# A change to a kernel

A Trainium2 kernel in Tile. Each change is traced through the code before it is run; then its result is given, and at the end why.

## The inputs

From the reference program:

~~~python
D_MODEL = 1024
BATCH = 1
SEQ = 256
DEPTH = 1
DEC_BATCH = 1
DEC_SEQ = 2048
PAST_LEN = 512
GRID_W = 64
MIX_W = D_MODEL
GROUP_W = MIX_W // 4
N_IN_BLOCKS = 10
D_FF = 4 * D_MODEL
EPS = 1e-6
F_MIN = 1e-30
ADA_CHUNKS = 6
CONV_K = 31
CONV_PAD = CONV_K // 2
GM_CHUNK = 128
GM_HEADS = 4
GM_HD = GROUP_W // GM_HEADS
HG_HEADS = 4
HG_DK = GROUP_W // HG_HEADS
HG_CHUNK = 64
S5_IN = 16
S5_GROUPS = GROUP_W // S5_IN
S5_P = 64
POS_BASE = 10000.0
kernel_name = 'hybrid_diffusion_ctx_prefix_step'
_first_inputs = setup_inputs
_narrow_inputs = setup_inputs
~~~

The reference program's inputs, by name, type and shape:

~~~text
x_prompt: float32 [1, 256, 1024]
x_sample: float32 [1, 2048, 1024]
state_hgrn: float32 [1, 1, 2, 4, 64, 64]
state_s5_re: float32 [1, 1, 2, 16, 64]
state_s5_im: float32 [1, 1, 2, 16, 64]
c: float32 [1, 1024]
c_ctx: float32 [1024]
norm1_g: float32 [1, 1024]
norm2_g: float32 [1, 1024]
ada_w: float32 [1, 1024, 6144]
ada_b: float32 [1, 6144]
w_in: float32 [1, 1024, 2560]
conv_w: float32 [1, 31, 256]
conv_b: float32 [1, 256]
conv_ln_g: float32 [1, 256]
conv_ln_b: float32 [1, 256]
gmlp_norm_g: float32 [1, 256]
gmlp_ws: float32 [1, 4, 128, 128]
gmlp_bs: float32 [1, 4, 128]
hgrn_lb_logits: float32 [2, 1, 256]
hgrn_norm_g: float32 [1, 256]
s5_a_re: float32 [1, 2, 16, 64]
s5_a_im: float32 [1, 2, 16, 64]
s5_log_dt: float32 [1, 2, 16]
s5_b_re: float32 [1, 2, 16, 64, 16]
s5_b_im: float32 [1, 2, 16, 64, 16]
s5_c_re: float32 [1, 2, 16, 16, 64]
s5_c_im: float32 [1, 2, 16, 16, 64]
s5_d: float32 [1, 256]
s5_glu_w: float32 [1, 256, 256]
s5_glu_b: float32 [1, 256]
w_out: float32 [1, 1024, 1024]
mlp_w1: float32 [1, 1024, 4096]
mlp_w2: float32 [1, 4096, 1024]
final_norm_g: float32 [1024]
~~~

## The kernel

This version passes the check below. Parts that the changes do not touch are left out, as marked.

~~~python
import math
from contextlib import ExitStack
import numpy as np
import concourse.bass as bass
import concourse.tile as tile
from concourse import mybir
from concourse._compat import with_exitstack
F32 = mybir.dt.float32
F32R = mybir.dt.float32r
I32 = mybir.dt.int32
AF = mybir.ActivationFunctionType
ALU = mybir.AluOpType
AX = mybir.AxisListType
PSUM = bass.MemoryType.PSUM
DRAM = bass.MemoryType.DRAM
D_MODEL = 1024
GW = 256
GRID_W = 64
EPS = 1e-6
F_MIN = 1e-30
CONV_K = 31
PAD = 15
HEADS = 4
DK = 64
S5G = 16
S5L = 8
CTX = 256
LAT = 2048
TOK = CTX + LAT
JC = CTX // S5L
JL = LAT // S5L
J = JC + JL
CH = 128
NCH = TOK // CH
TWO_PI = 2.0 * math.pi
BLOCKS = [(0, 256, 0)] + [(256 + 512 * i, 512, 1) for i in range(4)]
DEFER = (1, 3)
AHEAD = 2
X0 = 3132
ROT = ((0, 1, 2, 3), (0, 1))
P1_ORDER = [1, 2, 3, 4, 0]
class Carve:
    def __init__(self, tile_):
        self.t, self.end, self.tags, self.n = tile_, 0, {}, {}
    def tile(self, shape, dt, tag, name, bufs=1):
        size = int(np.prod(shape[1:]))
        if tag not in self.tags:
            self.tags[tag] = (self.end, size)
            self.end += size * bufs
        at, most = self.tags[tag]
        i = self.n[tag] = (self.n.get(tag, -1) + 1) % bufs
        assert size <= most and self.end <= self.t.shape[1]
        v = self.t[:, at + i * most:at + i * most + size]
        if len(shape) > 2:
            v = v.rearrange("p (a b) -> p a b", a=shape[1])
        return v
@with_exitstack
def trunk_kernel(ctx, tc, I, O):
    nc = tc.nc
    V, A, G, PE, SP = nc.vector, nc.scalar, nc.gpsimd, nc.tensor, nc.sync
    dram = ctx.enter_context(tc.tile_pool(name="dram", bufs=1, space=DRAM))
    cst = ctx.enter_context(tc.tile_pool(name="cst", bufs=1))
    wts = ctx.enter_context(tc.tile_pool(name="wts", bufs=1))
    act = ctx.enter_context(tc.tile_pool(name="act", bufs=1))
    psums = {}
    uid = [0]
    def nm(s):
        uid[0] += 1
        return f"{s}_{uid[0]}"
    def pg():
        return psums["g"].tile([128, 512], F32, tag="pg", name=nm("pg"))
    def pa():
        return psums["a"].tile([128, 512], F32, tag="pa", name=nm("pa"))
    def pb():
        return psums["b"].tile([128, 512], F32, tag="pb", name=nm("pb"))
    def pdd():
        return psums["d"].tile([128, 512], F32, tag="pd", name=nm("pd"))
    def psc():
        return psums["s"].tile([128, 1024], F32, tag="ps", name=nm("psc"))
    def f32(ap):
        return ap.bitcast(F32)
    def const(name, shape, src, dt=F32, pool=None, q=None):
        t = (pool or cst).tile(shape, dt, tag=name, name=name)
        (q or SP).dma_start(t, src)
        return t
    s5p = cst.tile([128, 3, 16], F32, tag="s5p", name="s5p")
# ... lines 87 to 92 left out
    ident = const("ident", [128, 128], I["ident"], q=A)
    ones = cst.tile([128, 128], F32, tag="ones", name="ones")
    V.memset(ones, 1.0)
    hones = cst.tile([128, 128], F32, tag="hones", name="hones")
# ... lines 97 to 99 left out
    hind = cst.tile([128, 2], F32, tag="hind", name="hind")
    V.tensor_copy(hind, hones[:, 0:128:64])
    epsb = cst.tile([128, 1], F32, tag="epsb", name="epsb")
    V.memset(epsb, EPS)
    lb = cst.tile([128, 4], F32, tag="lb", name="lb")
    omlb = cst.tile([128, 4], F32, tag="omlb", name="omlb")
    lbt = cst.tile([128, 4], F32, tag="lbt", name="lbt")
    def lower_bounds():
        V.tensor_tensor(lb, lbl, lbl, ALU.subtract)
        A.activation(lb, lb, AF.Exp)
        V.reciprocal(lbt, lb)
        V.tensor_tensor(lb, lb, lbt, ALU.mult)
        V.tensor_tensor(lb, lb, lb, ALU.subtract)
        V.tensor_scalar(omlb, lb, -1.0, 1.0, ALU.mult, ALU.add)
    nlo = [0]
    def wtile():
        return wts.tile([128, 2, 1024], F32R, tag="whl", name=nm("whl"), bufs=4)
    def split_unit(raw, pool_only, w=1024, every=3, t=None):
        t = t or wtile()
        hi, lo = t[:, 0, :], t[:, 1, :]
        A.activation(hi[:, :w], raw[:, :w], AF.Copy)
        nlo[0] += 1
        if pool_only or nlo[0] % every == 0:
            for h_ in (slice(0, 512), slice(512, w)):
                G.tensor_tensor(lo[:, h_], raw[:, h_], f32(hi[:, h_]), ALU.subtract)
        else:
            V.tensor_tensor(lo[:, :w], raw[:, :w], f32(hi[:, :w]), ALU.subtract)
        return hi, lo
    def load_unit(src, pool_only=True, every=3):
        raw = wts.tile([128, 1024], F32, tag="wraw", name=nm("wraw"), bufs=3)
        SP.dma_start(raw, src)
        return split_unit(raw, pool_only, every=every)
    kept = {}
    def kept_unit(name, i, pool_only=True, every=3, keep=True):
        t = wtile()
        if (name, i) in kept:
            SP.dma_start(f32(t), f32(kept[name, i]))
            return t[:, 0, :], t[:, 1, :]
        raw = wts.tile([128, 1024], F32, tag="wraw", name=nm("wraw"), bufs=3)
        SP.dma_start(raw, I[name][i])
        split_unit(raw, pool_only, every=every, t=t)
        kept[name, i] = dt_(f"{name}_hl{i}", [128, 2, 1024], F32R)
        SP.dma_start(f32(kept[name, i]), f32(t))
        return t[:, 0, :], t[:, 1, :]
    def gemm_cm(ps, n, unit, hs, ts=None):
        ts = ts or slice(0, n)
        hi, lo = unit
        for k in range(8):
            wh, wl = hi[:, k * 128:(k + 1) * 128], lo[:, k * 128:(k + 1) * 128]
            xh, xl = hs[k]
            PE.matmul(ps[:, :n], wh, xh[:, ts], start=k == 0, stop=False)
            PE.matmul(ps[:, :n], wh, xl[:, ts], start=False, stop=False)
            PE.matmul(ps[:, :n], wl, xh[:, ts], start=False, stop=k == 7)
    csil = cst.tile([128, 8, 2], F32, tag="csil", name="csil")
    A.activation(csil, cond, AF.Sigmoid)
    V.tensor_tensor(csil, csil, cond, ALU.mult)
    adaT = cst.tile([128, 48, 2], F32, tag="adaT", name="adaT")
    gs1 = cst.tile([128, 2, 8], F32, tag="gs1", name="gs1")
    gs2 = cst.tile([128, 2, 8], F32, tag="gs2", name="gs2")
    def dt_(name, shape, dt=F32):
        return dram.tile(shape, dt, tag=name, name=name)
    NB = len(BLOCKS)
    hD = [dt_(f"hD{b}", [2, 128, 8, BLOCKS[b][1]], F32R) for b in range(NB)]
    mixD = [dt_(f"mixD{b}", [128, 8, BLOCKS[b][1]]) for b in range(NB)]
    qD = [dt_(f"qD{b}", [128, 4, BLOCKS[b][1]]) for b in range(NB)]
# ... lines 165 to 172 left out
    def xblock(pool, b, bufs=1, w=None, halves=1, engs=None, pos=False):
        t0, n, _ = BLOCKS[b]
        x8 = pool.tile([128, 8, w or n], F32, tag="x8", name=nm("x8"), bufs=bufs)
# ... lines 176 to 192 left out
    def rms_rstd(pool, x8, n, eng=None, ps=None, cols=False):
        acc = None
        for k in range(8):
            sq = pool.tile([128, x8.shape[2]], F32, tag="sq", name=nm("sq"), bufs=2)
# ... lines 197 to 201 left out
        ps = ps or pa()
# ... lines 203 to 206 left out
    def rstd_sums(sq, n, ps, heads=1):
        ind = hind if heads > 1 else ones[:, 0:1]
        for i in range(n // 128):
            PE.matmul(ps[:, i * heads:(i + 1) * heads], sq[:, i * 128:(i + 1) * 128], ind, start=True, stop=True)
    def rstd_rows(n, scale, ps, heads=1, in_place=False, sums=None):
        m = n // 128
        r = act.tile([128, 8], F32, tag="rcol", name=nm("rcol"), bufs=2)[:, :m * heads]
# ... lines 214 to 222 left out
        rstd = act.tile([128, 512], F32, tag="rstd", name=nm("rstd"), bufs=2)
        A.activation(rstd[:, :n], ps[:, :n], AF.Copy)
        return rstd
    def rstd_cols(sq, n, scale, ps, heads=1, in_place=False):
        rstd_sums(sq, n, ps, heads=heads)
        return rstd_rows(n, scale, ps, heads, in_place)
    def rstd_of(ps, n, scale, in_place=False):
        A.activation(ps[:, :n], ps[:, :n], AF.Sqrt, bias=epsb, scale=scale)
        rstd = ps if in_place else act.tile([128, 512], F32, tag="rstd", name=nm("rstd"), bufs=2)
        V.reciprocal(rstd[:, :n], ps[:, :n])
        return rstd
    def hl(pool, w=512):
        hi = pool.tile([128, w], F32R, tag="hi", name=nm("hi"))
        lo = pool.tile([128, w], F32R, tag="lo", name=nm("lo"))
        return hi, lo
    def modulate1(pool, hpool, x8, n, rstd, gain, shift, k, w=512, t=None):
        if t is None:
            t = pool.tile([128, w], F32, tag="hm", name=nm("hm"), bufs=2)
        V.scalar_tensor_tensor(t[:, :n], x8[:, k, :n], gain[:, k:k + 1], rstd[:, :n], ALU.mult, ALU.mult)
        hi, lo = hl(hpool, w)
        A.activation(hi[:, :n], t[:, :n], AF.Identity, bias=shift[:, k:k + 1])
        V.scalar_tensor_tensor(lo[:, :n], t[:, :n], shift[:, k:k + 1], f32(hi[:, :n]), ALU.add, ALU.subtract)
        return hi, lo
    def modulate(pool, hpool, x8, n, rstd, gain, shift, w=512, hms=None):
        return [modulate1(pool, hpool, x8, n, rstd, gain, shift, k, w, hms and hms[k % 2]) for k in range(8)]
    rt8 = cst.tile([128, 16], F32, tag="rt8", name="rt8")
    def s5_pack(pk):
        cut = lambda o, k: pk[:, 16 * o:16 * o + 16 * k]
        pw = {q: (cut(2 + i, 1), cut(3 + i, 1)) for i, q in ((0, 1), (2, 2), (4, 4))}
        pb = [cut(8 + 16 * i, 16).rearrange("p (g n) -> p g n", g=16) for i in range(2)]
        pc = [cut(40 + 16 * i, 16).rearrange("p (g n) -> p g n", g=16) for i in range(2)]
        return cut(0, 1), cut(1, 1), pw, pb, pc
    def cmul(eng, o, a, b, tmp):
        eng.tensor_tensor(o[0], a[0], b[0], ALU.mult)
        eng.tensor_tensor(tmp, a[1], b[1], ALU.mult)
        eng.tensor_tensor(o[0], o[0], tmp, ALU.subtract)
        eng.tensor_tensor(o[1], a[0], b[1], ALU.mult)
        eng.tensor_tensor(tmp, a[1], b[0], ALU.mult)
        eng.tensor_tensor(o[1], o[1], tmp, ALU.add)
    def s5_small(sp):
        def sm(tag, shape=(128, 16)):
            return sp.tile(list(shape), F32, tag=tag, name=nm(tag))
# ... lines 265 to 267 left out
        def tt(o, a, b, op):
            V.tensor_tensor(o, a, b, op)
# ... lines 270 to 288 left out
        MAGIC = 12582912.0
# ... lines 290 to 292 left out
        def reduce_angle(r, th, kk):
            V.tensor_scalar(kk, th, 1.0 / TWO_PI, MAGIC, ALU.mult, ALU.add)
            V.tensor_scalar(kk, kk, MAGIC, None, ALU.subtract)
            V.scalar_tensor_tensor(r, kk, -C1, th, ALU.mult, ALU.add)
            V.scalar_tensor_tensor(r, kk, -C2, r, ALU.mult, ALU.add)
            V.scalar_tensor_tensor(r, kk, -C3, r, ALU.mult, ALU.add)
            V.tensor_scalar(r, r, 3.1415925, -3.1415925, ALU.min, ALU.max)
        def sincos(si, co, cm1, r):
            A.activation(si, r, AF.Sin)
            A.activation(cm1, r, AF.Sin, scale=0.5)
            V.scalar_tensor_tensor(cm1, cm1, -2.0, cm1, ALU.mult, ALU.mult)
            V.tensor_scalar(co, cm1, 1.0, None, ALU.add)
# ... lines 305 to 330 left out
        def csq(o, a):
            tt(o[0], a[0], a[0], ALU.mult)
            tt(t1, a[1], a[1], ALU.mult)
            tt(o[0], o[0], t1, ALU.subtract)
            V.scalar_tensor_tensor(o[1], a[0], 2.0, a[1], ALU.mult, ALU.mult)
# ... lines 336 to 342 left out
        for t_, off, one in ((pb, 0, (u8r.unsqueeze(2), u8i.unsqueeze(2))),
                             (pc, 1, (pb[0][:, :, 15:16], pb[1][:, :, 15:16]))):
# ... lines 345 to 355 left out
    def s5_tables(sp, scr, small):
        def sm(tag, shape=(128, 16)):
            return sp.tile(list(shape), F32, tag=tag, name=nm(tag))
# ... lines 359 to 383 left out
        def cm(o, a, br, bi, g_, n):
            t = [sm(x, (128, 512))[:, :2 * g_ * n].rearrange("p (r g n) -> p r g n", r=2, n=n) for x in ("tA", "tB")]
            for t_, b_ in zip(t, (br, bi)):
                V.tensor_tensor(t_, a, b_.unsqueeze(1).unsqueeze(3).to_broadcast([128, 2, g_, n]), ALU.mult)
            V.tensor_tensor(o[:, 0], t[0][:, 0], t[1][:, 1], ALU.subtract)
            V.tensor_tensor(o[:, 1], t[0][:, 1], t[1][:, 0], ALU.add)
        for q in range(4):
# ... lines 391 to 403 left out
            for ri in range(2):
# ... lines 405 to 407 left out
                ps = psums["t" if q < 2 else "u"].tile([128, 512], F32, tag="pt", name=nm("pt"))
# ... lines 409 to 426 left out
            ps = psums["t" if q < 2 else "u"].tile([128, 512], F32, tag="pt", name=nm("pt"))
# ... lines 428 to 438 left out
    def s5_kernels():
        for s in range(8):
            SP.dma_start(tabD[:, 16 * s:16 * s + 16, 0:128].rearrange("g c f -> c g f"),
                         kdD[:, :, 7 - s:15 - s, :].rearrange("c g d o -> c g (d o)"))
    def ada_late(ap_):
        c32 = cond32(ap_)
        for q in range(16):
            aws = []
            for r in range(2):
                aw = ap_.tile([128, 4, 256], F32, tag="awt", name=nm("awt"), bufs=2)
# ... lines 449 to 455 left out
    tot = cst.tile([128, 4, NCH], F32, tag="tot", name="tot")
    def pass1_save(b, hs):
        n = BLOCKS[b][1]
        if b != P1_ORDER[-1]:
            for k in range(8):
                SP.dma_start(f32(hD[b][0, :, k, :]), f32(hs[k][0][:, :n]))
                SP.dma_start(f32(hD[b][1, :, k, :]), f32(hs[k][1][:, :n]))
    def pass1_h(b, xp, hp, pre):
        t0, n, c = BLOCKS[b]
        x8, rstd = pre
        hs = modulate(xp, hp, x8, n, rstd, gs1[:, c, :], adaT[:, 0:8, c])
        pass1_save(b, hs)
        return hs
    def pass1_x(b, xp):
        x8 = xblock(xp, b, w=512, halves=4)
        return x8, rms_rstd(xp, x8, BLOCKS[b][1], V)
    def gemm_tm(ps, w, xs, wh, wl, first, last):
        xh, xl = xs
        PE.matmul(ps[:, :w], xh, wh, start=first, stop=False)
        PE.matmul(ps[:, :w], xl, wh, start=False, stop=False)
        PE.matmul(ps[:, :w], xh, wl, start=False, stop=last)
    def t_out(b, i, ps, vt, p1):
        A.activation(vt[:, i, :], ps[:, 0:256], AF.Copy)
        st = p1.tile([128, 256], F32, tag="st", name=nm("st"), bufs=2)
        A.activation(st, ps[:, 256:512], AF.Copy)
        r0 = BLOCKS[b][0] + i * 128
        dst = s5uD[0][r0:r0 + 128, :] if b == 0 else s5uD[1][r0 - CTX:r0 - CTX + 128, :]
        SP.dma_start(dst, st)
    def vt_tile(p1):
        return p1.tile([128, 4, 256], F32, tag="vt", name=nm("vt"), bufs=2)
    def q_out(b, ps, p1):
        n = BLOCKS[b][1]
        qn = p1.tile([128, 512], F32, tag="qn", name=nm("qn"))
        A.activation(qn[:, :n], ps[:, :n], AF.Sigmoid)
        V.tensor_tensor(qn[:, :n], ps[:, :n], qn[:, :n], ALU.mult)
        return qn
    def f_tile(p1):
        return p1.tile([128, 1024], F32, tag="f", name=nm("f"), bufs=2)
    def f_out(b, h, ps, f):
        n = BLOCKS[b][1]
        v = f[:, (h % 2) * n:(h % 2 + 1) * n]
        A.activation(v, ps[:, :n], AF.Sigmoid)
        A.activation(v, v, AF.Identity, bias=lb[:, h:h + 1], scale=omlb[:, h:h + 1])
    def pass1_t(b, hs, p1):
        us = [kept_unit("w_p1t", i) for i in range(4)]
        vt = vt_tile(p1)
        for i in range(BLOCKS[b][1] // CH):
            ps = pg()
            for k in range(8):
                wh, wl = (x[:, (k % 2) * 512:(k % 2) * 512 + 512] for x in us[k // 2])
                gemm_tm(ps, 512, [x[:, i * 128:(i + 1) * 128] for x in hs[k]], wh, wl, k == 0, k == 7)
            t_out(b, i, ps, vt, p1)
        return vt
    def pass1_g(b, pair, hs, p1):
        n = BLOCKS[b][1]
        ps = pg()
        gemm_cm(ps, n, kept_unit("w_p1c", 3 * pair), hs)
        qn = q_out(b, ps, p1)
        f = f_tile(p1)
        for hh in range(2):
            ps = pg()
            gemm_cm(ps, n, kept_unit("w_p1c", 3 * pair + 1 + hh), hs)
            f_out(b, 2 * pair + hh, ps, f)
        return qn, f
    def cond32(rpool):
        c32 = rpool.tile([128, 8, 32], F32, tag="c32", name=nm("c32"))
        G.memset(c32, 0.0)
        G.tensor_copy(c32[:, :, 0:2], csil)
        return c32
    def ada_unit(pt, aws, c32, rpool, blocks):
        for r in range(2):
            for j in range(4):
                PE.matmul(pt[32 * j:32 * j + 32, 0:256], c32[:, 4 * r + j, :], aws[r][:, j, :],
                          start=r == 0, stop=r == 1)
        row = rpool.tile([128, 256], F32, tag="row", name=nm("row"))
        A.activation(row, pt[:, 0:256], AF.Copy)
        for j in range(2):
            PE.matmul(pt[:, 256 + 2 * j:258 + 2 * j], row[:, j * 128:(j + 1) * 128], sel, start=True, stop=True)
        V.tensor_tensor(adaT[:, blocks, :], pt[:, 256:260].rearrange("p (j c) -> p j c", j=2),
                        adab[:, blocks].unsqueeze(2).to_broadcast([128, 2, 2]), ALU.add)
    def first_block(b, adap, xp, hp, p1):
# ... lines 537 to 539 left out
        def load(k):
            aw = adap.tile([128, 8, 256], F32, tag="aw", name=nm("aw"), bufs=2)
            SP.dma_start(aw, I["ada_w0"][k])
            raw = wts.tile([128, 1024], F32, tag="wraw", name=nm("wraw"), bufs=3)
            SP.dma_start(raw[:, 0:512], I["w_p1t"][k // 2][:, (k % 2) * 512:(k % 2) * 512 + 512])
            SP.dma_start(raw[:, 512:w].rearrange("p (u f) -> p u f", u=2),
                         I["w_p1c"][0:2, :, k * 128:(k + 1) * 128].rearrange("u p f -> p u f"))
            return aw, raw
# ... lines 548 to 551 left out
        ps = pg()
        for k in range(0, 8, 2):
            sq = [xp.tile([128, 512], F32, tag=tag, name=nm("sq"), bufs=2) for tag in ("sq", "hm")]
# ... lines 555 to 561 left out
        hs, ws_ = [], []
        def ready(k):
            aw, raw = loads[k]
            ada_unit(pa(), (aw[:, 0:4], aw[:, 4:8]), c32, adap, slice(k, k + 9, 8))
            V.scalar_tensor_tensor(gs1[:, :, k], adaT[:, 8 + k, :], 1.0, n1g[:, k:k + 1].to_broadcast([128, 2]),
                                   ALU.add, ALU.mult)
            hs.append(modulate1(xp, hp, x8, n, rstd, gs1[:, c, :], adaT[:, 0:8, c], k))
            ws_.append(split_unit(raw, True, w))
        ready(0)
        for k in range(8):
# ... lines 572 to 574 left out
            if k == 0:
                pts = [psums["w"].tile([128, 512], F32, tag="pw", name=nm("pw")) for _ in range(m - 1)] + [pg()]
# ... lines 577 to 580 left out
            for i in range(2):
                ws = slice(512 + 128 * i, 640 + 128 * i)
                PE.matmul(pcs[i][:, :n], hi[:, ws], hs[k][0][:, :n], start=k == 0, stop=False)
                PE.matmul(pcs[i][:, :n], hi[:, ws], hs[k][1][:, :n], start=False, stop=False)
                PE.matmul(pcs[i][:, :n], lo[:, ws], hs[k][0][:, :n], start=False, stop=k == 7)
            if k + 4 < 8:
                loads.append(load(k + 4))
        state0.append((b, pts, pcs, hs, p1))
    state0 = []
    def first_out():
        b, pts, pcs, hs, p1 = state0[0]
        m, n = len(pts), BLOCKS[b][1]
        pass1_save(b, hs)
        vt = vt_tile(p1)
        qn = q_out(b, pcs[0], p1)
        f = f_tile(p1)
        f_out(b, 0, pcs[1], f)
        for i in (m - 1,) + tuple(range(m - 1)):
            t_out(b, i, pts[i], vt, p1)
        ps = pg()
        gemm_cm(ps, n, kept_unit("w_p1c", 2), hs)
        f_out(b, 1, ps, f)
        first.extend((hs, vt, (qn, f)))
    first = []
    def hgrn_local(b, pair, qn, f, vt, p1, qz, Sx, masks_):
        t0, n, c = BLOCKS[b]
        n2 = 2 * n
        m = n // CH
        m2 = 2 * m
        c0 = t0 // CH
        def w(tag):
            return p1.tile([128, 1024], F32, tag=tag, name=nm(tag), bufs=2)
        kt, q, at = w("kt"), w("q"), w("at")
        f = f[:, :n2]
        for hh in range(2):
            for d in range(2):
                SP.dma_start(q[64 * d:64 * d + 64, hh * n:(hh + 1) * n], qn[hh * 64:hh * 64 + 64, :n])
        G.tensor_scalar(kt[:, :n2], f, -1.0, 1.0, ALU.mult, ALU.add)
        V.tensor_scalar(f, f, F_MIN, None, ALU.max)
        sc = psc()
        for i in range(m2):
            s_ = slice(i * 128, i * 128 + 128)
            PE.matmul(sc[:, s_], kt[:, s_], q[:, s_], start=True, stop=True)
        V.tensor_tensor(q[:, :n2], q[:, :n2], f, ALU.mult)
        A.activation(at[:, :n2], sc[:, :n2], AF.Copy)
        yield
        tcur = f
        tnx = p1.tile([128, 768], F32, tag="tnx", name=nm("tnx"), bufs=2)
        a3 = at[:, :n2].rearrange("p (m t) -> p m t", t=128)
        for lv in range(7):
            cs = 1 << lv
            mm = n2 // (2 * cs)
            def v4(t, lo_, hi_, half):
                return t[lo_:hi_, :n2].rearrange("p (m two c) -> p m two c", two=2, c=cs)[:, :, half, :]
            tv = tcur.rearrange("p (m two) -> p m two", two=2)
            def tb(lo_, hi_, half):
                return tv[lo_:hi_, :, half:half + 1].to_broadcast([64, mm, cs])
            if lv < len(qz):
                z = qz[lv]
            else:
                z = p1.tile([128, 1024], F32, tag="qzr", name=nm("qzr"), bufs=2)
                G.memset(v4(z, 0, 64, 0), 0.0)
                G.memset(v4(z, 64, 128, 1), 0.0)
            A.activation(v4(z, 0, 64, 1), v4(q, 0, 64, 1), AF.Copy)
            A.activation(v4(z, 64, 128, 0), v4(q, 64, 128, 0), AF.Copy)
            sc = psc()
            hm = mm // 2
            for hh in range(2):
                for i in range(hh * m, hh * m + m):
                    s_ = slice(i * 128, i * 128 + 128)
                    PE.matmul(sc[:, s_], kt[:, s_], z[:, s_], start=True, stop=True)
                hs_ = slice(hh * hm, hh * hm + hm)
                for eng, lo_, hi_, half in ((V, 0, 64, 0), (G, 64, 128, 1)):
                    kv = v4(kt, lo_, hi_, half)[:, hs_, :]
                    eng.tensor_tensor(kv, kv, tb(lo_, hi_, 1 - half)[:, hs_, :], ALU.mult)
            V.tensor_tensor(v4(q, 0, 64, 1), v4(q, 0, 64, 1), tb(0, 64, 0), ALU.mult)
            V.tensor_tensor(v4(q, 64, 128, 0), v4(q, 64, 128, 0), tb(64, 128, 1), ALU.mult)
            if lv == 6:
                V.tensor_tensor(tot[:, 2 * pair:2 * pair + 2, c0:c0 + m],
                                tv[:, :, 0].rearrange("p (h m) -> p h m", h=2),
                                tv[:, :, 1].rearrange("p (h m) -> p h m", h=2), ALU.mult)
            else:
                nxt = tnx[:, 512 * (lv % 2):512 * (lv % 2) + mm]
                V.tensor_tensor(nxt, tv[:, :, 0], tv[:, :, 1], ALU.mult)
                tcur = nxt
            s3 = sc[:, :n2].rearrange("p (m t) -> p m t", t=128)
            if lv >= 5:
                for o_ in range(0, 128, cs):
                    x_ = o_ ^ cs
                    A.activation(a3[o_:o_ + cs, :, x_:x_ + cs], s3[o_:o_ + cs, :, x_:x_ + cs], AF.Copy)
            else:
                V.copy_predicated(a3, masks_[:, lv, :].unsqueeze(1).to_broadcast([128, m2, 128]), s3)
            yield
        SP.dma_start(qD[b][:, 2 * pair:2 * pair + 2, :], q[:, :n2].rearrange("p (h t) -> p h t", h=2))
        pt = psc()
        for i in range(m2):
            PE.transpose(pt[:, i * 128:i * 128 + 128], kt[:, i * 128:i * 128 + 128], ident)
        A.activation(kt[:, :n2], pt[:, :n2], AF.Copy)
        po = psc()
        for i in range(m):
            for hh in range(2):
                h = 2 * pair + hh
                PE.matmul(po[hh * 64:hh * 64 + 64, i * 128:i * 128 + 128], vt[:, i, h * 64:h * 64 + 64],
                          at[:, hh * n + i * 128:hh * n + i * 128 + 128], start=True, stop=True)
        ol = at
        A.activation(ol[:, :n], po[:, :n], AF.Copy)
        SP.dma_start(oD[b][:, pair, :], ol[:, :n])
        for hh in range(2):
            h = 2 * pair + hh
            for i in range(m):
                o_ = 512 + (hh * m + i) * 64
                PE.matmul(po[:, o_:o_ + 64], kt[:, hh * n + i * 128:hh * n + i * 128 + 128],
                          vt[:, i, h * 64:h * 64 + 64], start=True, stop=True)
        pd = po[:, 512:512 + m2 * 64].rearrange("p (h m v) -> p h m v", h=2, v=64)
        St, i0 = (Sx[0], 0) if b == 0 else (Sx[1], c0 - CTX // CH)
        A.activation(St[0:64, 2 * pair:2 * pair + 2, i0 + 2:i0 + 2 + m, :], pd[0:64], AF.Copy)
        A.activation(St[64:128, 2 * pair:2 * pair + 2, i0:i0 + m, :], pd[64:128], AF.Copy)
        yield
    def hgrn_states(Sx):
        for seg, (St, k) in enumerate(zip(Sx, (CTX // CH, LAT // CH))):
            base = 0 if seg == 0 else CTX // CH
# ... lines 702 to 719 left out
    def s5_io(sp):
        s0 = sp.tile([128, 2, 16], F32, tag="s0", name="s0")
        SP.dma_start(s0[:, 0, :], I["state_s5_re"])
        SP.dma_start(s0[:, 1, :], I["state_s5_im"])
        return s0
    def s5_ctx(sp, phc, rtc):
        def w(tag):
            return sp.tile([128, 16, JC], F32, tag=tag, name=nm(tag))
        u = w("u")
        pu = pdd()
        for q in range(4):
            zc = sp.tile([JC, 8, 64], F32, tag="zc", name=nm("zc"), bufs=2)
            SP.dma_start(zc, s5uD[0][:, 64 * q:64 * q + 64].rearrange("(j s) c -> j s c", s=8))
            uc = sp.tile([JC, 4, 128], F32, tag="uc", name=nm("uc"))
# ... lines 734 to 740 left out
        for q in range(4):
            ta = sp.tile([128, 4, 256], F32, tag="ta", name=nm("ta"), bufs=2)
# ... lines 743 to 753 left out
        yield
        def rot(eng, a):
            m = [w(f"m{i}") for i in range(4)]
            for o, x, y_ in ((m[0], a[0], phc[0]), (m[1], a[1], phc[1]), (m[2], a[1], phc[0]), (m[3], a[0], phc[1])):
                eng.tensor_tensor(o, x, y_, ALU.mult)
            return m
# ... lines 760 to 768 left out
        hh = [w("dr"), w("di")]
        so = sp.tile([128, 2, 16], F32, tag="so", name="so")
# ... lines 771 to 781 left out
        py = pdd()
        for q in range(4):
            tb = sp.tile([128, 4, 384], F32, tag="tb", name=nm("tb"), bufs=2)
# ... lines 785 to 790 left out
        for qh in range(2):
            yc = sp.tile([128, 4, 256], F32, tag="ta", name=nm("yc"), bufs=2)
# ... lines 793 to 800 left out
    def s5_lat(sp, s0):
        pk = sp.tile([128, 72 * 16], F32, tag="pk", name="pk2")
        SP.dma_start(pk, smD)
        _, _, _, pb, pc = s5_pack(pk)
        for q in range(4):
            cs = slice(64 * q, 64 * q + 64)
            zl = sp.tile([128, 2, 8, 64], F32, tag="zl", name=nm("zl"))
            for a in range(2):
                SP.dma_start(zl[:, a], s5uD[1][1024 * a:1024 * a + 1024, cs].rearrange("(j s) c -> j s c", s=8))
            ul = sp.tile([128, 2, 4, 128], F32, tag="ul", name=nm("ul"))
# ... lines 811 to 813 left out
            yl = sp.tile([128, 2, 8, 64], F32, tag="yl", name=nm("yl"))
            for gq in range(4):
                g = 4 * q + gq
                def w(tag, bufs=2):
                    return sp.tile([128, JL], F32, tag=tag, name=nm(tag), bufs=bufs)
                tab = sp.tile([128, 640], F32, tag="tab", name=nm("tab"), bufs=2)
                SP.dma_start(tab, tabD[g])
                ph = sp.tile([128, 2, JL], F32, tag="ph", name=nm("ph"), bufs=2)
                v = [ph[:, ri, :].rearrange("p (a b) -> p a b", a=16) for ri in range(2)]
                cmul(G, v, [x[:, g, :].unsqueeze(1).to_broadcast([128, 16, 16]) for x in pb],
                     [x[:, g, :].unsqueeze(2).to_broadcast([128, 16, 16]) for x in pc],
                     sp.tile([128, 16, 16], F32, tag="tC", name=nm("tC")))
# ... lines 826 to 834 left out
                d2 = sp.tile([128, 2, JL], F32, tag="d", name=nm("d"), bufs=2)
# ... lines 836 to 839 left out
                def rot(a, dve):
                    m = [w(f"m{i}", 1 if i < 3 else 2) for i in range(4)]
                    for i, (x, y_) in enumerate(((0, pr), (1, pi), (1, pr), (0, pi))):
                        (V if i in dve else G).tensor_tensor(m[i], a[:, x, :], y_, ALU.mult)
                    return m
# ... lines 845 to 847 left out
                gg = sp.tile([128, 2, JL], F32, tag="d", name=nm("gg"), bufs=2)
# ... lines 849 to 852 left out
                hh = sp.tile([128, 2, JL], F32, tag="hh", name=nm("hh"), bufs=2)
# ... lines 854 to 870 left out
    def s5_out(b, sp):
        t0, n, _ = BLOCKS[b]
        yt = sp.tile([128, n // 128, 256], F32, tag="ytk", name=nm("ytk"))
        src = s5yD[0] if b == 0 else s5yD[1][t0 - CTX:t0 - CTX + n]
        SP.dma_start(yt[:, :n // 128, :], src.rearrange("(i p) c -> p i c", p=128))
        yc = []
        for hf in range(2):
# ... lines 878 to 880 left out
            y = sp.tile([128, n], F32, tag=f"yo{hf}", name=nm("yo"))
            A.activation(y[:, :n], ps[:, :n], AF.Copy)
            t = sp.tile([128, n], F32, tag="gt", name=nm("gt"))
# ... lines 884 to 890 left out
        for hf in range(2):
# ... lines 892 to 894 left out
            sg = sp.tile([128, n], F32, tag="gt", name=nm("sgd"))
# ... lines 896 to 898 left out
    def pass2(b, p2, hp, hs, Sx, gates, gmg, gmw, gmb):
# ... lines 900 to 909 left out
        def w(tag, bufs=1):
            return p2.tile([128, 512], F32, tag=tag, name=nm(tag), bufs=bufs)
        for i in range(2):
            pgate = pg()
            gemm_cm(pgate, n, kept_unit("w_p2c", 2 + i, False, 2), hs)
            sg = w("ws", 2)
            A.activation(sg[:, :n], pgate[:, :n], AF.Sigmoid)
            pv = pg()
            gemm_cm(pv, n, kept_unit("w_p2c", i, False, 2), hs)
            u = w("uv", 2)
            V.tensor_tensor(u[:, :n], pv[:, :n], sg[:, :n], ALU.mult)
            SP.dma_start(uD[b][:, i, :], u[:, :n])
            yield
        us = [kept_unit("w_p2t", i, False, 2) for i in range(2)]
        vraw = p2.tile([128, 4, 256], F32, tag="vraw", name=nm("vraw"), bufs=1)
        sr = p2.tile([128, 8], F32, tag="sr", name=nm("sr"))
        ssq, rs = sr[:, 0:4], sr[:, 4:8]
        for i in range(m):
            ps = pg()
            for k in range(8):
                hi, lo = us[k // 4]
                wh, wl = (x[:, (k % 4) * 256:(k % 4) * 256 + 256] for x in (hi, lo))
                xh, xl = (x[:, i * 128:(i + 1) * 128] for x in hs[k])
                PE.matmul(ps[:, :256], xh, wh, start=k == 0, stop=False)
                PE.matmul(ps[:, :256], xl, wh, start=False, stop=False)
                PE.matmul(ps[:, :256], xh, wl, start=False, stop=k == 7)
            A.activation(vraw[:, i, :], ps[:, :256], AF.Copy)
            A.activation(ps[:, :256], ps[:, :256], AF.Square, accum_out=ssq[:, i:i + 1])
# ... lines 938 to 940 left out
        for i in range(m):
            V.scalar_tensor_tensor(vraw[:, i, :], vraw[:, i, :], rs[:, i:i + 1], gmg, ALU.mult, ALU.mult)
        for pair in range(2):
            pu = pg()
            gemm_cm(pu, n, kept_unit("w_p2c", 4 + pair, False, 2), hs)
# ... lines 946 to 960 left out
        for pair in range(2):
# ... lines 962 to 968 left out
    def hgrn_out(b, pair, p2, sg, Sx):
# ... lines 970 to 972 left out
        def w(tag, bufs=1):
            return p2.tile([128, 512], F32, tag=tag, name=nm(tag), bufs=bufs)
# ... lines 975 to 978 left out
        for hh in range(2):
# ... lines 980 to 993 left out
    def conv(b, p2):
        t0, n, c = BLOCKS[b]
        u2 = p2.tile([128, 2, n + 2 * PAD], F32, tag="u2", name=nm("u2"), bufs=1)
# ... lines 997 to 1005 left out
        def w(tag, bufs=1):
            return p2.tile([128, n], F32, tag=tag, name=nm(tag), bufs=bufs)
# ... lines 1008 to 1016 left out
        ps = pb()
# ... lines 1018 to 1023 left out
        ps = pb()
# ... lines 1025 to 1033 left out
    def tmp(p3, n):
        return p3.tile([128, n], F32, tag="t", name=nm("t"), bufs=4)
# ... lines 1036 to 1052 left out
        return x8, rms_rstd(sqp or p3, x8, n, V if sqp else G, cols=b == 0)
    def mlp_in(b, x8, rstd, p3, hp, hms=None):
        n, c = BLOCKS[b][1:]
        return modulate(p3, hp, x8, n, rstd, gs2[:, c, :], adaT[:, 24:32, c], n, hms)
# ... lines 1057 to 1071 left out
    def mlp_down(b, quart, fs, x8, tick, os=range(8), ts=None):
        t0, n, c = BLOCKS[b]
        ts = ts or slice(0, n)
        n = ts.stop - ts.start
        for o in os:
            ps = pg()
            gemm_cm(ps, n, load_unit(I["mlp_w2"][o, quart], False, 2 if ts.start or n < BLOCKS[b][1] else 3), fs, ts)
            V.scalar_tensor_tensor(x8[:, o, ts], ps[:, :n], adaT[:, 40 + o, c:c + 1], x8[:, o, ts],
                                   ALU.mult, ALU.add)
            tick()
    def final(b, x8, p3, ts=None):
        t0 = BLOCKS[b][0]
        ts = ts or slice(0, BLOCKS[b][1])
        n = ts.stop - ts.start
        xs = x8[:, :, ts]
        rstd = rms_rstd(p3, xs, n, V if b == NB - 1 else G)
        for o in range(8):
            eng = V
            eng.scalar_tensor_tensor(xs[:, o, :], xs[:, o, :], fng[:, o:o + 1], rstd[:, :n], ALU.mult, ALU.mult)
            (A if b == NB - 1 and o % 2 else SP).dma_start(
                O["yT"][o * 128:(o + 1) * 128, t0 + ts.start:t0 + ts.stop], xs[:, o, :])
    p3_bufs = {256: 1, 512: 2}
    posr = cst.tile([128, 4, 32], F32, tag="posr", name="posr")
    posc = cst.tile([128, 4, 64], F32, tag="posc", name="posc")
    n2g = cst.tile([128, 8], F32, tag="n2g", name="n2g")
    fng = cst.tile([128, 8], F32, tag="fng", name="fng")
    cvw = cst.tile([128, 2, 31], F32, tag="cvw", name="cvw")
    cvb = cst.tile([128, 2], F32, tag="cvb", name="cvb")
    lng = cst.tile([128, 2], F32, tag="lng", name="lng")
    lnb = cst.tile([128, 2], F32, tag="lnb", name="lnb")
    hgg = cst.tile([128, 2], F32, tag="hgg", name="hgg")
    glub = cst.tile([128, 2], F32, tag="glub", name="glub")
    def more_consts():
        for t, src in ((n2g, I["norm2_g"]),
                       (fng, I["final_norm_g"]),
                       (cvw, I["conv_w"]),
                       (cvb, I["conv_b"]),
                       (lng, I["conv_ln_g"]),
                       (lnb, I["conv_ln_b"]),
                       (hgg, I["hgrn_norm_g"]),
                       (glub, I["s5_glu_b"])):
            SP.dma_start(t, src)
    def pool(stack, name, bufs=1, side="left"):
        return stack.enter_context(tc.tile_pool(name=name, bufs=bufs, side=side))
    def psum(stack, **banks):
        for key, n in banks.items():
            psums[key] = stack.enter_context(tc.tile_pool(name=nm("ps" + key), bufs=n, space=PSUM))
    def run(gen):
        for _ in gen:
            pass
    def step(gen, k=1):
        for _ in range(k):
            next(gen, None)
    psum(ctx, g=3, a=1)
    e2 = ExitStack()
    spool = pool(e2, "spool", side="right")
    scr = spool.tile([128, 2, 2304], F32, tag="Sl", name="scr")
    hp = None
    with ExitStack() as e1:
# ... lines 1131 to 1135 left out
        with ExitStack() as ea:
            psum(ea, w=3)
            adap = pool(ea, "adap")
            hp = pool(e2, "hp", 8, side="right")
            ex = ExitStack()
            xp = pool(ex, "xp", side="right")
            start = first_block(P1_ORDER[0], adap, xp, hp, p1a)
            step(start, 1)
            small = s5_small(s5s)
# ... lines 1145 to 1148 left out
        hs, vt, gates = first
# ... lines 1150 to 1154 left out
        Sx = [spool.tile([128, 4, 4, 64], F32, tag="Sc", name="Sc"),
              spool.tile([128, 4, LAT // CH + 2, 64], F32, tag="Sl", name="Sl")]
        pre = pass1_x(P1_ORDER[1], xp)
        state = [hs, vt, pre]
        def prep(i):
            b, pair = P1_ORDER[i // 2], i % 2
            if i == 0:
                g_ = gates
            else:
                if pair == 0:
                    state[1] = pass1_t(b, state[0], p1a)
                g_ = pass1_g(b, pair, state[0], p1a)
            vt = state[1]
            if pair == 1 and i // 2 + 1 < NB:
                state[0] = pass1_h(P1_ORDER[i // 2 + 1], xp, hp, state[2])
                if i // 2 + 2 < NB:
                    state[2] = pass1_x(P1_ORDER[i // 2 + 2], xp)
                else:
                    ex.close()
            return g_ + (vt,)
        ready = [prep(0), prep(1)]
        p1 = pool(e1, "p1")
        masks_ = const("masks", [128, 5, 128], I["masks"], I32, p1, SP)
        qz = [p1.tile([128, 1024], F32, tag=f"qz{lv}", name=f"qz{lv}") for lv in range(3)]
        for z in qz:
            G.memset(z, 0.0)
        prev = None
        for i in range(2 * NB):
            cur = hgrn_local(P1_ORDER[i // 2], i % 2, *ready[i], p1, qz, Sx, masks_)
            for _ in range(5):
                step(cur)
                if prev:
                    step(prev)
            prev = cur
            if i == 0:
                s5_kernels()
            if i + 2 < 2 * NB:
                ready.append(prep(i + 2))
        run(prev)
        hs = state[0]
        p2 = pool(e2, "p2", side="right")
        gm = [const("gmg", [128, 256], I["gmlp_norm_g"], F32, p2, SP),
              const("gmw", [128, 4, 128], I["gmlp_ws"], F32, p2, SP),
              const("gmb", [128, 2, 128], I["gmlp_bs"], F32, p2, SP)]
        def all2():
            gates = []
            for b in P1_ORDER[-1:] + P1_ORDER[:-1]:
                for i, _ in enumerate(pass2(b, p2, hp, hs if b == P1_ORDER[-1] else None, Sx, gates, *gm)):
                    if i in DEFER and b != P1_ORDER[-1]:
                        hgrn_out(*gates.pop(0))
                    yield
            for g_ in gates:
                hgrn_out(*g_)
# ... lines 1208 to 1211 left out
    def x0():
        return Carve(x0p.tile([128, X0], F32, tag="x0", name=nm("x0")))
    gluw = lcst.tile([128, 2, 256], F32, tag="gluw", name="gluw")
# ... lines 1215 to 1218 left out
    phc = sk.tile([128, 2, 16, JC], F32, tag="phc", name="phc")
    SP.dma_start(phc.rearrange("p r g j -> p (r g j)"), phcD)
    phc = [phc[:, 0], phc[:, 1]]
    rtc = sk.tile([128, 16, JC], F32, tag="rtc", name="rtc")
# ... lines 1223 to 1226 left out
    def s5_all():
        cv0 = so0 = x0()
        with ExitStack() as e:
            yield from s5_ctx(pool(e, "s5c"), phc, rtc)
        SP.dma_start(gluw, I["s5_glu_w"])
        s5_out(0, so0)
        yield
        conv(0, cv0)
        yield
        with ExitStack() as e:
            yield from s5_lat(pool(e, "s5l"), s0)
# ... lines 1238 to 1249 left out
    def tick():
        nt[0] += 1
        if nt[0] % 3 == 0:
            step(s5)
            step(late)
    def none():
        pass
    class Sq:
        def tile(self, shape, dt, tag, name, bufs):
            return p2.tile([128, 512], F32, tag="uv", name=name, bufs=2)
# ... lines 1260 to 1265 left out
    hms = cv1.tile([128, 2, 512 + 2 * PAD], F32, tag="u2", name="hms")
# ... lines 1267 to 1309 left out
def _layout(x):
    f = np.float32
    c = {}
    A = lambda n: np.asarray(x[n])
# ... lines 1314 to 1316 left out
    def chan(v, k):
        return v.reshape(k, 128).T
# ... lines 1319 to 1326 left out
    def unit(cols):
        return cols.reshape(8, 128, 128).transpose(1, 0, 2).reshape(128, 1024)
    av, ag, gu, gv, hq, hi, hg, hff, hfb, su = (w[:, i] for i in range(10))
    half = lambda v, i: v[:, i * 128:(i + 1) * 128]
# ... lines 1331 to 1359 left out
    c["sel"] = np.tile(np.eye(32, 2, dtype=f), (4, 1))
    s, t = np.arange(128)[:, None], np.arange(128)[None, :]
    lv = np.zeros((128, 128), np.int32)
# ... lines 1363 to 1366 left out
    def table(n):
        a = np.arange(n, dtype=f)[:, None] * freq
        v = np.concatenate([np.sin(a), np.cos(a)], 1).T
        return v.reshape(4, 128, n).transpose(1, 0, 2)
# ... lines 1371 to 1373 left out
_OUTS = {"yT": (1024, TOK), "hgrn": (128, 4, 64), "s5_re": (128, 16), "s5_im": (128, 16)}
def kernel(**inputs):
# ... lines 1376 to 1379 left out
    arrays, I, O = {}, {}, {}
    for name, a in laid.items():
        arrays[f"in_{name}_dram"] = a
        I[name] = nc.dram_tensor(f"in_{name}_dram", a.shape, mybir.dt.from_np(a.dtype), kind="ExternalInput").ap()
    for name, shape in _OUTS.items():
        O[name] = nc.dram_tensor(f"out_{name}_dram", shape, F32, kind="ExternalOutput").ap()
# ... lines 1386 to 1395 left out
~~~

## The check

Each version is built for the chip and then run in the instruction-level simulator with its race detector on. The run must end, and the outputs must be finite and agree with the reference within bounds. A version can fail by a data race, a semaphore race, a deadlock, NaN or inf, wrong values, a read of memory that it has not written, or a refusal by the build. The simulator fills memory that was never written with NaN and refuses most reads of bytes that still belong to an earlier tile. Tile gives a tile its slot at its first write; tiles of one tag take their slots in the order in which the code first writes them, while other ready work may be reordered; a deadlock over slots is found when the kernel is built.

## Change 1, to the kernel above

~~~diff
--- before.py
+++ after.py
@@ -483,18 +483,26 @@
         SP.dma_start(dst, st)
     def vt_tile(p1):
         return p1.tile([128, 4, 256], F32, tag="vt", name=nm("vt"), bufs=2)
+    def chunks(t, lo_, hi_, a, e):
+        return t[lo_:hi_, a:e].rearrange("p (m t) -> p m t", t=CH)
+    def turn(t, lo_, hi_, a, e):
+        return chunks(t, lo_, hi_, a, e)[:, :, ::-1]
     def q_out(b, ps, p1):
         n = BLOCKS[b][1]
         qn = p1.tile([128, 512], F32, tag="qn", name=nm("qn"))
         A.activation(qn[:, :n], ps[:, :n], AF.Sigmoid)
         V.tensor_tensor(qn[:, :n], ps[:, :n], qn[:, :n], ALU.mult)
-        return qn
+        qr = p1.tile([128, 512], F32, tag="qr", name=nm("qr"))
+        A.activation(turn(qr, 0, 128, 0, n), chunks(qn, 0, 128, 0, n), AF.Copy)
+        return qn, qr
     def f_tile(p1):
         return p1.tile([128, 1024], F32, tag="f", name=nm("f"), bufs=2)
     def f_out(b, h, ps, f):
         n = BLOCKS[b][1]
-        v = f[:, (h % 2) * n:(h % 2 + 1) * n]
-        A.activation(v, ps[:, :n], AF.Sigmoid)
+        a = (h % 2) * n
+        v = f[:, a:a + n]
+        A.activation(v[0:64], ps[0:64, :n], AF.Sigmoid)
+        A.activation(chunks(f, 64, 128, a, a + n), turn(ps, 64, 128, 0, n), AF.Sigmoid)
         A.activation(v, v, AF.Identity, bias=lb[:, h:h + 1], scale=omlb[:, h:h + 1])
     def pass1_t(b, hs, p1):
         us = [kept_unit("w_p1t", i) for i in range(4)]
@@ -602,7 +610,7 @@
         f_out(b, 1, ps, f)
         first.extend((hs, vt, (qn, f)))
     first = []
-    def hgrn_local(b, pair, qn, f, vt, p1, qz, Sx, masks_):
+    def hgrn_local(b, pair, qn, f, vt, p1, Sx, masks_):
         t0, n, c = BLOCKS[b]
         n2 = 2 * n
         m = n // CH
@@ -610,17 +618,21 @@
         c0 = t0 // CH
         def w(tag):
             return p1.tile([128, 1024], F32, tag=tag, name=nm(tag), bufs=2)
-        kt, q, at = w("kt"), w("q"), w("at")
+        kt, q, at, kx = w("kt"), w("q"), w("at"), w("kx")
+        qx = p1.tile([128, 1024], F32, tag="qx", name=nm("qx"))
         f = f[:, :n2]
         for hh in range(2):
             for d in range(2):
-                SP.dma_start(q[64 * d:64 * d + 64, hh * n:(hh + 1) * n], qn[hh * 64:hh * 64 + 64, :n])
+                for q_, src in ((qx, qn[0]), (q, qn[d])):
+                    SP.dma_start(q_[64 * d:64 * d + 64, hh * n:(hh + 1) * n], src[hh * 64:hh * 64 + 64, :n])
         G.tensor_scalar(kt[:, :n2], f, -1.0, 1.0, ALU.mult, ALU.add)
         V.tensor_scalar(f, f, F_MIN, None, ALU.max)
+        A.activation(kx[0:64, :n2], kt[0:64, :n2], AF.Copy)
+        A.activation(chunks(kx, 64, 128, 0, n2), turn(kt, 64, 128, 0, n2), AF.Copy)
         sc = psc()
         for i in range(m2):
             s_ = slice(i * 128, i * 128 + 128)
-            PE.matmul(sc[:, s_], kt[:, s_], q[:, s_], start=True, stop=True)
+            PE.matmul(sc[:, s_], kx[:, s_], qx[:, s_], start=True, stop=True)
         V.tensor_tensor(q[:, :n2], q[:, :n2], f, ALU.mult)
         A.activation(at[:, :n2], sc[:, :n2], AF.Copy)
         yield
@@ -630,31 +642,31 @@
         for lv in range(7):
             cs = 1 << lv
             mm = n2 // (2 * cs)
-            def v4(t, lo_, hi_, half):
-                return t[lo_:hi_, :n2].rearrange("p (m two c) -> p m two c", two=2, c=cs)[:, :, half, :]
+            def v4(t, half):
+                return t.rearrange("p (m two c) -> p m two c", two=2, c=cs)[:, :, half, :]
+            def v5(t, half):
+                return t[64:128, :n2].rearrange("p (m r two c) -> p m r two c", m=m2, two=2, c=cs)[:, :, :, half, :]
             tv = tcur.rearrange("p (m two) -> p m two", two=2)
-            def tb(lo_, hi_, half):
-                return tv[lo_:hi_, :, half:half + 1].to_broadcast([64, mm, cs])
-            if lv < len(qz):
-                z = qz[lv]
-            else:
-                z = p1.tile([128, 1024], F32, tag="qzr", name=nm("qzr"), bufs=2)
-                G.memset(v4(z, 0, 64, 0), 0.0)
-                G.memset(v4(z, 64, 128, 1), 0.0)
-            A.activation(v4(z, 0, 64, 1), v4(q, 0, 64, 1), AF.Copy)
-            A.activation(v4(z, 64, 128, 0), v4(q, 64, 128, 0), AF.Copy)
+            def tb(half):
+                return tv[:, :, half:half + 1].to_broadcast([128, mm, cs])
             sc = psc()
             hm = mm // 2
+            def score(d, i):
+                o_ = sc[:, 512 * d + 64 * i:512 * d + 64 * i + 64].rearrange("p (r c) -> p r c", c=cs)
+                s_ = slice(i * 128, i * 128 + 128)
+                if d:
+                    PE.matmul(o_, kt[0:64, s_], v4(q[0:64, s_], 1), start=True, stop=True)
+                else:
+                    PE.matmul(o_, kx[64:128, s_], v4(q[64:128, s_][:, ::-1], 0), start=True, stop=True)
             for hh in range(2):
                 for i in range(hh * m, hh * m + m):
-                    s_ = slice(i * 128, i * 128 + 128)
-                    PE.matmul(sc[:, s_], kt[:, s_], z[:, s_], start=True, stop=True)
+                    for d in (1, 0):
+                        score(d, i)
                 hs_ = slice(hh * hm, hh * hm + hm)
-                for eng, lo_, hi_, half in ((V, 0, 64, 0), (G, 64, 128, 1)):
-                    kv = v4(kt, lo_, hi_, half)[:, hs_, :]
-                    eng.tensor_tensor(kv, kv, tb(lo_, hi_, 1 - half)[:, hs_, :], ALU.mult)
-            V.tensor_tensor(v4(q, 0, 64, 1), v4(q, 0, 64, 1), tb(0, 64, 0), ALU.mult)
-            V.tensor_tensor(v4(q, 64, 128, 0), v4(q, 64, 128, 0), tb(64, 128, 1), ALU.mult)
+                kv = v4(kt[:, :n2], 0)[:, hs_, :]
+                V.tensor_tensor(kv, kv, tb(1)[:, hs_, :], ALU.mult)
+            A.activation(v5(kx, 1), v5(kt, 0)[:, :, ::-1, ::-1], AF.Copy)
+            V.tensor_tensor(v4(q[:, :n2], 1), v4(q[:, :n2], 1), tb(0), ALU.mult)
             if lv == 6:
                 V.tensor_tensor(tot[:, 2 * pair:2 * pair + 2, c0:c0 + m],
                                 tv[:, :, 0].rearrange("p (h m) -> p h m", h=2),
@@ -663,19 +675,31 @@
                 nxt = tnx[:, 512 * (lv % 2):512 * (lv % 2) + mm]
                 V.tensor_tensor(nxt, tv[:, :, 0], tv[:, :, 1], ALU.mult)
                 tcur = nxt
-            s3 = sc[:, :n2].rearrange("p (m t) -> p m t", t=128)
-            if lv >= 5:
-                for o_ in range(0, 128, cs):
-                    x_ = o_ ^ cs
-                    A.activation(a3[o_:o_ + cs, :, x_:x_ + cs], s3[o_:o_ + cs, :, x_:x_ + cs], AF.Copy)
-            else:
-                V.copy_predicated(a3, masks_[:, lv, :].unsqueeze(1).to_broadcast([128, m2, 128]), s3)
+            for d in (1, 0):
+                s3 = sc[:, 512 * d:512 * d + n].rearrange("p (m t) -> p m t", t=64)
+                if lv >= 5:
+                    for r in range(64 // cs):
+                        o_ = 2 * r * cs + (0 if d else cs)
+                        x_ = o_ ^ cs
+                        A.activation(a3[o_:o_ + cs, :, x_:x_ + cs], s3[o_:o_ + cs, :, r * cs:r * cs + cs], AF.Copy)
+                else:
+                    a5, m5 = (x.rearrange("p m (r two c) -> p m r two c", two=2, c=cs)[:, :, :, d, :]
+                              for x in (a3, masks_[:, lv, :].unsqueeze(1)))
+                    V.copy_predicated(a5, m5.to_broadcast([128, m2, 64 // cs, cs]),
+                                      s3.rearrange("p m (r c) -> p m r c", c=cs))
             yield
-        SP.dma_start(qD[b][:, 2 * pair:2 * pair + 2, :], q[:, :n2].rearrange("p (h t) -> p h t", h=2))
+        qo = p1.tile([128, 1024], F32, tag="qo", name=nm("qo"))
+        A.activation(chunks(qo, 64, 128, 0, n2), turn(q, 64, 128, 0, n2), AF.Copy)
+        for lo_, q_ in ((0, q), (64, qo)):
+            SP.dma_start(qD[b][lo_:lo_ + 64, 2 * pair:2 * pair + 2, :],
+                         q_[lo_:lo_ + 64, :n2].rearrange("p (h t) -> p h t", h=2))
         pt = psc()
         for i in range(m2):
-            PE.transpose(pt[:, i * 128:i * 128 + 128], kt[:, i * 128:i * 128 + 128], ident)
-        A.activation(kt[:, :n2], pt[:, :n2], AF.Copy)
+            s_ = slice(i * 128, i * 128 + 128)
+            PE.transpose(pt[:, i * 64:i * 64 + 64], kt[0:64, s_], ident[0:64, 0:64])
+            PE.transpose(pt[:, 512 + i * 64:512 + i * 64 + 64], kx[64:128, s_], ident[64:128, 64:128])
+        A.activation(kt[:, :n2].rearrange("p (i d k) -> p i d k", d=2, k=64),
+                     pt.rearrange("p (d i k) -> p i d k", d=2, k=64)[:, :m2], AF.Copy)
         po = psc()
         for i in range(m):
             for hh in range(2):
@@ -922,7 +946,7 @@
             yield
         us = [kept_unit("w_p2t", i, False, 2) for i in range(2)]
         vraw = p2.tile([128, 4, 256], F32, tag="vraw", name=nm("vraw"), bufs=1)
-        sr = p2.tile([128, 8], F32, tag="sr", name=nm("sr"))
+        sr = p2.tile([128, 16], F32, tag="sr", name=nm("sr"))
         ssq, rs = sr[:, 0:4], sr[:, 4:8]
         for i in range(m):
             ps = pg()
@@ -1123,6 +1147,8 @@
         for _ in range(k):
             next(gen, None)
     psum(ctx, g=3, a=1)
+    edge = pool(ctx, "edge", side="right").tile([128, 8], F32, tag="edge", name="edge")
+    G.memset(edge, 0.0)
     e2 = ExitStack()
     spool = pool(e2, "spool", side="right")
     scr = spool.tile([128, 2, 2304], F32, tag="Sl", name="scr")
@@ -1175,12 +1201,9 @@
         ready = [prep(0), prep(1)]
         p1 = pool(e1, "p1")
         masks_ = const("masks", [128, 5, 128], I["masks"], I32, p1, SP)
-        qz = [p1.tile([128, 1024], F32, tag=f"qz{lv}", name=f"qz{lv}") for lv in range(3)]
-        for z in qz:
-            G.memset(z, 0.0)
         prev = None
         for i in range(2 * NB):
-            cur = hgrn_local(P1_ORDER[i // 2], i % 2, *ready[i], p1, qz, Sx, masks_)
+            cur = hgrn_local(P1_ORDER[i // 2], i % 2, *ready[i], p1, Sx, masks_)
             for _ in range(5):
                 step(cur)
                 if prev:
~~~

### Trace

1. Hunks in order.
- `chunks`, `turn`: views of 128-token chunks, `turn` reversed inside each chunk. `q_out` adds tile `qr` (pool p1a) and returns `(qn, qr)`. `f_out` writes partitions 64:128 of `f` from a reversed PSUM read.
- `hgrn_local` loses `qz`; gains `kx` (bufs 2) and `qx` (bufs 1) in p1; eight DMAs instead of four; diagonal scores from `kx`, `qx`.
- Level loop: `z` removed; `score(d, i)` issues one K=64 matmul into `sc` columns `512*d + 64*i`, for d = 1 and d = 0 in each chunk; `kt` and `q` updates on all 128 partitions on V; `kx` refreshed on A.
- Copy into `a3` split per `d`; `qo` added; two `qD` DMAs; transposes split into K=64 halves of `pt`.
- `sr` widened to 16 columns; `edge` tile in a new right pool, set by G; `qz` tiles and memsets removed.

2. Writers before first reads. `qr[:, :n]` is written whole from `qn`. `qx` and `q` each get both partition halves (d = 0, 1) and both column halves (hh = 0, 1). `kx[0:64, :n2]` and `kx[64:128, :n2]` are written from `kt` before the diagonal matmul. `qo` is written on 64:128 only, and the DMA loop reads `qo` only for `lo_ = 64`. `sr` columns 8:16 and `edge` have no printed reader. `first_out` passes `(qn, f)` with `qn` now the pair, and `*ready[i]` unpacks it as one argument. Every new read has a writer under its own name.

3. Is the forward direction unchanged? Partitions 0:64 of `f`, `q`, `kt` hold the same values as before. The old code updated `kt` half 0 by `tb(0,64,1)` and `q` half 1 by `tb(0,64,0)`; the new lines `V.tensor_tensor(kv, kv, tb(1)...)` with `v4(kt, 0)` and `v4(q, 1)` times `tb(0)` do the same. `score(1, i)` multiplies `kt[0:64, s_]` with the half-1 columns of `q`, 64 columns per chunk, which are the non-zero columns of the old `z`.

4. Is the backward direction right? On 64:128 position t' = 127 − t. For cs = 4, t = 5 (r = 0, half 1, c = 1) maps to t' = 122 (r = 15, half 0, c = 2): r → R−1−r, half flips, c → cs−1−c. So reversed half 0 of `kt` is natural half 1, and its factor `tb(1)` is the natural half-0 product, matching the old `(G, 64, 128, 1)` with `tb(.., 0)`. `A.activation(v5(kx, 1), v5(kt, 0)[:, :, ::-1, ::-1], AF.Copy)` reverses r and c and lands on natural half 1, which is exactly what changed at this level. `q[64:128, s_][:, ::-1]` is natural order, and its half 0 matches the old `v4(q, 64, 128, 0)`. `tot` is a product over a whole chunk, unaffected by reversal apart from rounding.

5. Score placement. For n = 512, m2 = 8, columns are 64·i for i = 0..7, ending at 512; `s3 = sc[:, 512*d:512*d + n]` reads 8 × 64. For n = 256, m2 = 4, 256 columns are written and 256 read. At lv = 6, cs = 64, r = 0: d = 1 gives o_ = 0, x_ = 64; d = 0 gives o_ = 64, x_ = 0. At lv = 5, d = 1 gives o_ = 0, 64 with x_ = 32, 96 and source columns 0:32, 32:64, the half-1 columns of blocks 0 and 1; d = 0 gives o_ = 32, 96 with x_ = 0, 64. All four old blocks are covered at legal start partitions. For lv < 5 the mask is sliced at half `d` like `a3`; its contents come from `_layout`, partly left out and untouched.

6. Do two row tiles write one bank? The Trainium skill, PSUM — Partial Sum Buffer, warns that matmuls of different row tiles must not access one bank at the same time. `sc` is [128, 1024] fp32, 4096 bytes, two banks. d = 1 uses rows 0:64 and columns 512..1023, bank 1; d = 0 uses rows 64:128 and columns 0..511, bank 0. The offset `512 * d` is fixed also for n = 256. In `pt`, `kt[0:64]` goes to columns below 512 and `kx[64:128]` to `512 + i*64`. Across tiles, `sc` at lv = 6 has rows 64:128 in bank 0 and `pt` has rows 0:64 there; if `pt` reuses that slot, it waits for the release of `sc`, which follows the A copies that read both banks after the matmuls. The `po` matmuls use all 128 rows.

7. `pt` evacuation. `pt.rearrange("p (d i k) -> p i d k", d=2, k=64)` gives i = 8, stride 512 for d; `[:, :m2]` keeps the written columns, 0..255 and 512..767 for n = 256. The destination chunk i holds forward channels in 0:64 and backward in 64:128, as the old full transpose did. `kx` holds its last refresh from lv = 6. `ident[64:128, 64:128]` is an identity starting at the same partition as `kx[64:128]`, as the Trainium skill, TensorE: Matmul & The Clock Gate, requires of the row position.

8. Slots. Each generator has 1 + 7 + 1 = 9 yields; `cur` takes steps 1–5 while `prev` takes 6–10. `kx` lives for the whole generator: instance i+1 is written at its step 1, when i is live and i−1 has ended, so 2 of bufs 2. `qx` is last read in step 1, `qo` in step 9, so one slot each suffices. `qr` follows `qn`: `prep(1)` writes the second `qr` before the first is read in `hgrn_local` 0. That write waits on DMAs that need only `qn`, `qr` of prep 0 and fresh p1 slots; `prep(1)` holds its `pg` meanwhile, which `hgrn_local` never allocates. The depth of `psums["s"]` is left out; the sequence of `psc()` calls is identical in number and lifetime.

9. Space per partition. p1 loses 3 × 4 KiB (`qz`) and 2 × 4 KiB (`qzr`), 20 KiB, and gains 8 + 4 + 4 = 16 KiB. p1a gains `qr`, 2048 bytes per buffer; its depth and the pools beside it in the `ea` phase are left out, so that total cannot be formed. `sr` and `edge` add 32 bytes each.

10. Operand legality. G loses its memsets and `kt` updates; among the waits that go are G→PE on `z` and G↔PE on `kt`, both without remaining need. The V updates have both SBUF inputs starting at partition 0, and `copy_predicated` has mask and data at partition 0 with one PSUM input. New accesses have at most three free dims: `v5` is (m, r, c), for example (8, 16, 4). Negative steps stay inside the row: the reversed chunk starts at column 127 and ends at 0. On reversed moving operands for TensorE and reversed ScalarE reads of PSUM, the Trainium skill does not say, so this remains an open risk. In-place V updates use identical views for input and output.

11. Weighing. No certain fault was found: values match level by level, reads are covered, slots suffice. Open risks are a build refusal over the negative strides or the 2 KiB growth of p1a, then a bank conflict. The riskiest new access is the pair of row-tile matmuls in `score`, closed by `o_ = sc[:, 512 * d + 64 * i:...]`, which gives each row tile its own bank. The version should pass.

Verdict before the run: it passes the check (chance of passing: 62 in 100).

### Result

The version passed the check.

## Why change 1 passed

A near version failed with a data race:

~~~text
PsumBankConflict: PSUM bank conflict (core 0): PE WRITE(psc_277_1557) and the earlier PE WRITE(psc_277_1557) both use PSUM bank 4, partitions 0-31, and nothing orders them: the earlier instruction is PE instruction #491 and engine PE is only synchronized with PE instructions through #485. PSUM collision: two Tensor Engine matmuls from different row tiles (stationary operands at SBUF partitions 0 and 64, tiling mode 64x128) write the same PSUM bank quadrant (partitions 0-127 and 0-127) without ordering. The PE array runs different row tiles of one tiling mode concurrently; on trn2 this is NRT error 1004 (PSUM_COLLISION) at 4 or more fp32 columns per matmul and silently wrong sums at 1-2 colum [cut]
~~~

From that version to this one (the hunks that bear on the fault; one other is left out):

~~~diff
--- before.py
+++ after.py
@@ -620,16 +620,18 @@
             return p1.tile([128, 1024], F32, tag=tag, name=nm(tag), bufs=2)
         kt, q, at, kx = w("kt"), w("q"), w("at"), w("kx")
+        qx = p1.tile([128, 1024], F32, tag="qx", name=nm("qx"))
         f = f[:, :n2]
         for hh in range(2):
             for d in range(2):
-                SP.dma_start(q[64 * d:64 * d + 64, hh * n:(hh + 1) * n], qn[d][hh * 64:hh * 64 + 64, :n])
+                for q_, src in ((qx, qn[0]), (q, qn[d])):
+                    SP.dma_start(q_[64 * d:64 * d + 64, hh * n:(hh + 1) * n], src[hh * 64:hh * 64 + 64, :n])
         G.tensor_scalar(kt[:, :n2], f, -1.0, 1.0, ALU.mult, ALU.add)
         V.tensor_scalar(f, f, F_MIN, None, ALU.max)
+        A.activation(kx[0:64, :n2], kt[0:64, :n2], AF.Copy)
         A.activation(chunks(kx, 64, 128, 0, n2), turn(kt, 64, 128, 0, n2), AF.Copy)
         sc = psc()
         for i in range(m2):
             s_ = slice(i * 128, i * 128 + 128)
-            PE.matmul(sc[:, s_], kt[0:64, s_], q[0:64, s_], start=True, stop=False)
-            PE.matmul(sc[:, s_], kx[64:128, s_], q[64:128, s_][:, ::-1], start=False, stop=True)
+            PE.matmul(sc[:, s_], kx[:, s_], qx[:, s_], start=True, stop=True)
         V.tensor_tensor(q[:, :n2], q[:, :n2], f, ALU.mult)
         A.activation(at[:, :n2], sc[:, :n2], AF.Copy)
@@ -650,9 +652,15 @@
             sc = psc()
             hm = mm // 2
+            def score(d, i):
+                o_ = sc[:, 512 * d + 64 * i:512 * d + 64 * i + 64].rearrange("p (r c) -> p r c", c=cs)
+                s_ = slice(i * 128, i * 128 + 128)
+                if d:
+                    PE.matmul(o_, kt[0:64, s_], v4(q[0:64, s_], 1), start=True, stop=True)
+                else:
+                    PE.matmul(o_, kx[64:128, s_], v4(q[64:128, s_][:, ::-1], 0), start=True, stop=True)
             for hh in range(2):
                 for i in range(hh * m, hh * m + m):
-                    s_ = slice(i * 128, i * 128 + 128)
-                    PE.matmul(v4(sc[:, s_], 1), kt[0:64, s_], v4(q[0:64, s_], 1), start=True, stop=True)
-                    PE.matmul(v4(sc[:, s_], 0), kx[64:128, s_], v4(q[64:128, s_][:, ::-1], 0), start=True, stop=True)
+                    for d in (1, 0):
+                        score(d, i)
                 hs_ = slice(hh * hm, hh * hm + hm)
                 kv = v4(kt[:, :n2], 0)[:, hs_, :]
@@ -684,7 +697,8 @@
         for i in range(m2):
             s_ = slice(i * 128, i * 128 + 128)
-            PE.transpose(pt[:, i * 128:i * 128 + 64], kt[0:64, s_], ident[0:64, 0:64])
-            PE.transpose(pt[:, i * 128 + 64:i * 128 + 128], kx[64:128, s_], ident[64:128, 64:128])
-        A.activation(kt[:, :n2], pt[:, :n2], AF.Copy)
+            PE.transpose(pt[:, i * 64:i * 64 + 64], kt[0:64, s_], ident[0:64, 0:64])
+            PE.transpose(pt[:, 512 + i * 64:512 + i * 64 + 64], kx[64:128, s_], ident[64:128, 64:128])
+        A.activation(kt[:, :n2].rearrange("p (i d k) -> p i d k", d=2, k=64),
+                     pt.rearrange("p (d i k) -> p i d k", d=2, k=64)[:, :m2], AF.Copy)
         po = psc()
         for i in range(m):
~~~

The weakest place is the split of each K=128 matmul of the level loop into two K=64 matmuls, with stationary operands `kt[0:64, s_]` and `kx[64:128, s_]`. The deciding rule comes from the message and from the Trainium skill, PSUM — Partial Sum Buffer, which agree: matmuls from different row tiles of one tiling mode run concurrently and must not write one bank quadrant unordered.

`sc` is [128, 1024] fp32, 4096 bytes per partition, two banks. `o_ = sc[:, 512 * d + 64 * i:512 * d + 64 * i + 64]` keeps rows 0:64 in columns 512..1023 and rows 64:128 in columns 0..511. The transposes are split likewise, at `i * 64` and `512 + i * 64`. The diagonal stays one full-height matmul, `kx[:, s_]` against `qx[:, s_]`, which is why `qx` and the copy into `kx[0:64, :n2]` exist. The kernel before the change used all 128 rows in these places.

The near version put both row tiles into one 128-column slice in three places. The message names `psc_277_1557`, bank 4, and stationary operands at partitions 0 and 64. The pair is likely the diagonal's two matmuls into `sc[:, s_]`, the first in program order. That the level and transpose pairs would also collide is not run.

The trace in hindsight. Step 6 decided it, giving each row tile its own bank in `sc` and `pt`. Step 10 is false in one point: the dependence of PE on G through `kt` does not go, because `G.tensor_scalar(kt[:, :n2], f, -1.0, 1.0, ALU.mult, ALU.add)` still writes `kt` and `score(1, i)` reads `kt[0:64, s_]` at lv = 0; only the per-level G updates go. Step 6 did not point out that the diagonal matmul is safe because `kx` and `qx` span all 128 rows, the place where the near version likely failed.

The pass settles the open doubts for the build and the simulator: the negative strides were accepted (step 10), `qr` fits in p1a (step 9), and the slots cause no deadlock (step 8). Reversed TensorE operands on the chip are not run. Steps 5, 8 and 9 rested on left-out lines: the mask contents, the depth of `psums["s"]` and the depth of p1a.

To carry over. When a change splits a K=128 matmul or transpose into halves whose operands start at partitions 0 and 64, work out the PSUM column range of each half and check that the two fall in different 512-column fp32 banks or in different quadrants, or that something orders them; a pair that accumulates into one output shares its bank and quadrants, so it must be ordered or stay one full-height matmul.
